# A change to a kernel

A Trainium2 kernel in raw Bass. Each change is traced through the code before it is run; then its result is given, and at the end why.

## The inputs

From the reference program:

~~~python
D_MODEL = 1024
BATCH = 1
SEQ = 512
DEPTH = 2
HEAD_DIM = 64
A_HEADS = 6
A_PAIRS = ((128, 1), (512, 4), (2048, 16))
B_HEADS = 4
B_QK_DIM = 32
B_V_DIM = 2 * B_QK_DIM
C_HEADS = 6
C_Q_LORA = 256
C_KV_LORA = 128
C_NOPE = 64
C_ROPE = 32
C_V = 64
ROPE_THETA = 10000.0
MIX_WIDTH = (A_HEADS + B_HEADS + C_HEADS) * HEAD_DIM
A_COLS = 3 * A_HEADS * HEAD_DIM
B_COLS = B_HEADS * (2 * 2 * B_QK_DIM + B_V_DIM)
C_COLS = C_Q_LORA + C_KV_LORA + C_ROPE
IN_COLS = A_COLS + B_COLS + C_COLS
NUM_BUCKETS = 32
MAX_DISTANCE = 2048
BIAS_HEADS = A_HEADS + B_HEADS
FF_DIM = -(-8 * D_MODEL // (3 * 256)) * 256
Q_BLOCK = 128
DEEPNORM_ALPHA = (2 * DEPTH) ** 0.25
DEEPNORM_BETA = (8 * DEPTH) ** -0.25
LN_EPS = 1e-5
LATENT_EPS = 1e-6
SUBLN_EPS = 1e-5
DEPTH_2 = 1
GRID_W = 64
CTX_LEN = 256
RET_HEADS = 4
RET_QK_DIM = 256
RET_V_DIM = 512
RET_CHUNK = 128
CONV_DIM = D_MODEL
CONV_WIDTH = 31
D_FF = 2816
ROPE_BASE = 10000.0
EPS = 1e-6
N_MOD = 9
RET_QK_W = RET_HEADS * RET_QK_DIM
def setup_inputs(seed=0):
    out = dict(first_inputs(seed))
    for name, value in second_inputs(seed + 1).items():
        if name != "x":
            out[name + "_2"] = value
    return out
def setup_inputs(seed=0):
    import zlib
    import numpy as np
    out = dict(_drawn_inputs(seed))
    spreads = {}
    factors = {'q_norm_g': 6.09, 'kv_norm_g': 3.589}
    for name, (base, spread) in spreads.items():
        noise = np.random.default_rng([zlib.crc32(name.encode()), seed]).standard_normal(out[name].shape)
        drawn = base * np.exp(spread * noise) if base else spread * noise
        out[name] = __import__('jax').numpy.asarray(drawn.astype(out[name].dtype))
    for name, factor in factors.items():
        out[name] = (out[name] * factor).astype(out[name].dtype)
    return out
~~~

## The kernel

This version passes the check below. Parts that the changes do not touch are left out, as marked.

~~~python
import math
from contextlib import ExitStack
import numpy as np
import concourse.bass as bass
from concourse import mybir
F32 = mybir.dt.float32
F32R = mybir.dt.float32r
ALU = mybir.AluOpType
ACT = mybir.ActivationFunctionType
ADD, SUB, MUL, MAX, MIN = ALU.add, ALU.subtract, ALU.mult, ALU.max, ALU.min
D = 1024
S = 512
SC = 256
DEPTH = 2
FF = 2816
ALPHA = (2 * DEPTH) ** 0.25
HIDDEN = [range(0, 6), range(6, 12), range(12, 17), range(17, 22)]
# ... lines 18 to 24 stand in the diff
VOFF = {}
NVEC = 0
for _name, _n in VECS:
    VOFF[_name] = NVEC
    NVEC += _n
def cols(first, n):
    return [range(first + 128 * i, first + 128 * i + 128) for i in range(n)]
def weight_plan():
# ... lines 33 to 49 stand in the diff
        t = cols(0, 6)
        for i in range(3):
            panel(("qkA", i), "w_in", l, range(8), t[2 * i:2 * i + 2])
# ... lines 53 to 69 left out
        vn = []
        for h in range(0, 6, 2):
            vn.append(list(range(128 * h + 64, 128 * h + 128)) + list(range(128 * h + 192, 128 * h + 256)))
# ... lines 73 to 81 stand in the diff
        for i in range(2):
            panel(("v", h, i), "w_in_2", 0, range(4 * i, 4 * i + 4), cols(2048 + 512 * h, 4))
        panel(("cv", 2 * h), "w_in_2", 0, range(8), [cols(6144 + 256 * h, 1)[0], cols(7168 + 256 * h, 1)[0]])
# ... lines 85 to 91 left out
    for f in range(0, 8, 2):
        panel(("gb", f), "w_in_2", 0, range(8), cols(9216 + 128 * f, 2))
    for f in range(0, 8, 2):
# ... lines 95 to 101 stand in the diff
        assert p["blocks"] <= 16
        p["at"] = at
        at += p["blocks"] * 128 * 128
    return plan, at
def lay_weights(inputs):
    plan, size = weight_plan()
    out = np.zeros(size, np.float32)
    for p in plan:
        srcs = p["src"] if isinstance(p["src"], tuple) else (p["src"],) * len(p["tiles"])
        view = out[p["at"]:p["at"] + p["blocks"] * 16384].reshape(128, len(p["ks"]), len(p["tiles"]), 128)
        k0, nk = p["ks"][0], len(p["ks"])
        for t, (src, cs) in enumerate(zip(srcs, p["tiles"])):
            w = inputs[src][p["layer"]][128 * k0:128 * (k0 + nk)]
            pad = sum(c < 0 for c in cs)
            if isinstance(cs, range):
                part = w[:, cs[0]:cs[-1] + 1]
            else:
                part = w[:, np.asarray(cs[pad:])]
# ... lines 120 to 158 left out
class Lane:
    def __init__(self, sem):
        self.sem, self.n, self.ops, self.seen = sem, 0, [], {}
    def wait(self, tokens):
        for t in tokens:
            if t is None or t == ():
                continue
            if isinstance(t, list):
                self.wait(t)
            elif self.seen.get(id(t[0]), 0) < t[1]:
                self.seen[id(t[0])] = t[1]
                self.ops.append(("wait", t[0], t[1]))
    def run(self, op, w, signal=True):
        self.wait(w)
# ... lines 173 to 176 left out
        self.ops.append(("op", op, self.sem, 1))
        return (self.sem, self.n)
    def last(self):
        return (self.sem, self.n)
    def replay(self, eng):
        for o in self.ops:
            if o[0] == "wait":
# ... lines 184 to 188 left out
class Slot:
    def __init__(self, ap):
        self.ap, self.tokens, self.taken = ap, [], False
    @property
    def free(self):
        return self.tokens
    @free.setter
    def free(self, tokens):
        self.tokens, self.taken = tokens, False
class Ring:
    def __init__(self, slots):
        self.slots, self.i = [x if isinstance(x, Slot) else Slot(x) for x in slots], 0
    def next(self):
        for _ in self.slots:
            s = self.slots[self.i % len(self.slots)]
            self.i += 1
            if not s.taken:
                break
        assert not s.taken
        s.taken = True
        return s
def build(nc, a, out, stop=None):
    plan, _ = weight_plan()
# ... lines 212 to 214 left out
    with ctx:
        def sb(name, shape, kb, dt=F32):
            return nc.alloc_sbuf_tensor_at(name, shape, dt, offset=base + int(kb * KB))
        def sem(name):
            return ctx.enter_context(nc.semaphore(name))
        PE, AC, VE, GP, SP = (Lane(sem("s_" + n)) for n in ("pe", "act", "dve", "pool", "sp"))
        banks = [ctx.enter_context(nc.psum_tensor(f"ps{i}", [128, 512], F32)) for i in range(8)]
        PB = Ring([b[:, :] for b in banks[:4]])
        OB = Ring([b[:, :] for b in banks[4:]])
        AB = Ring(PB.slots + OB.slots[:2])
        ZB = Ring(OB.slots[2:])
        def act(o, i, func, w, scale=1.0, bias=0.0, accum=None):
            if accum is None:
                return AC.run(lambda e: e.activation(o, i, func, bias=bias, scale=scale), w)
            return AC.run(lambda e: e.activation(o, i, func, bias=bias, scale=scale, accum_out=accum), w)
        def copy(L, o, i, w):
            if L is AC:
                return act(o, i, ACT.Copy, w)
            return L.run(lambda e: e.tensor_copy(o, i), w)
        def tt(o, x, y, op, w, L=VE):
            return L.run(lambda e: e.tensor_tensor(o, x, y, op), w)
        def ts(o, x, s1, op0, w, s2=None, op1=None, L=VE):
            if op1 is None:
                return L.run(lambda e: e.tensor_scalar(o, x, s1, None, op0), w)
            return L.run(lambda e: e.tensor_scalar(o, x, s1, s2, op0, op1), w)
        def stt(o, x, s, y, op0, op1, w):
            return VE.run(lambda e: e.scalar_tensor_tensor(out=o, in0=x, scalar=s, in1=y, op0=op0, op1=op1), w)
        def recip(o, i, w):
            return VE.run(lambda e: e.reciprocal(o, i), w)
        def mm(o, l, r, start, stop, w=(), signal=False):
            return PE.run(lambda e: e.matmul(o, l, r, start=start, stop=stop), w, signal)
        def mm3(o, l, r, start, stop, w=(), signal=False):
            mm(o, l[0], r[0], start, False, w)
            mm(o, l[0], r[1], False, False)
            return mm(o, l[1], r[0], False, stop, signal=signal)
        def dma(L, o, i, w, s, n):
            L.wait(w)
            L.ops.append(("op", lambda e: e.dma_start(o, i), s, 16))
            return (s, 16 * n)
        def raw(ap):
            return ap.bitcast(F32)
        def split(o, i, w):
            t = copy(AC, o[0], i, w)
            return tt(o[1], i, raw(o[0]), SUB, [t, w])
# ... lines 259 to 264 left out
        X = sb("X", [128, 8, 512], 48)
        A1 = (sb("A1h", [128, 8, 512], 64, F32R), sb("A1l", [128, 8, 512], 80, F32R))
        mats = sb("mats", [128, 512], 96)
        ident, flip, ones, half = (mats[:, 128 * i:128 * i + 128] for i in range(4))
        vec = sb("vec", [128, NVEC], 98)
        small = sb("small", [128, 416], 100)
        R = 101.75
        def v(name, i=0, n=1):
            return vec[:, VOFF[name] + i:VOFF[name] + i + n]
        sm_at = [0]
        def sm(n=1):
            sm_at[0] += n
            assert sm_at[0] <= 416
            return small[:, sm_at[0] - n:sm_at[0]]
        s_ld = [sem(f"s_ld{i}") for i in range(12)]
        s_w = [sem(f"s_w{i}") for i in range(2)]
# ... lines 281 to 285 left out
        stream = [p for p in plan if not p["raw"]]
        mods = [p for p in plan if p["raw"]]
        made = []
        def w_panel(q, buf, slot, s, n):
            w = q["blocks"] * 128
            src = bass.AP(wd.tensor, q["at"], [[w, 128], [1, w]])
            p = Panel()
            p.load = dma(SP, buf[:, 0:w], src, slot.free, s, n)
            p.n, p.nt, p.key, p.raw, p.buf = w, len(q["tiles"]), q["key"], q["raw"], buf
            return p
# ... lines 296 to 310 left out
        at = [0]
        def w_take(key):
            i = at[0]
            at[0] += 1
            assert stream[i]["key"] == key, (stream[i]["key"], key)
            w_prep(i)
            w_prep(i + 1)
            return made[i]
        def w_block(p, k, t, n=1):
            o = (k * p.nt + t) * 128
            if p.raw:
                return p.buf[:, o:o + 128 * n]
            return whi[p.i % 2][:, o:o + 128 * n], wlo[p.i % 2][:, o:o + 128 * n]
        def w_done(p, tok):
            hl[p.i % 2].free = [tok]
            w_load(p.i + 2)
        class Op:
            def __init__(self, pair, n):
                self.pair, self.n, self.tok = pair, n, [None] * 32
                self.read = []
            def at(self, k, lo=0, hi=None):
                hi = self.n if hi is None else hi
                return self.pair[0][:, k, lo:hi], self.pair[1][:, k, lo:hi]
        def product(bank, p, t, op, k0=0, w=(), cs=None):
            nk = p.n // 128 // p.nt
            o = bank.ap[:, 0:op.n] if cs is None else bank.ap[:, cs:cs + op.n]
            tok = None
            for k in range(nk):
                tok = mm3(o, w_block(p, k, t), op.at(k0 + k), k == 0, k == nk - 1,
                          [p.ready, bank.free, op.tok[k0 + k], w] if k == 0 else [op.tok[k0 + k]], k == nk - 1)
            return tok
        def product2(p, op, tiles=(0, 1), order=None):
            order = list(range(p.n // 128 // p.nt)) if order is None else order
            bs = [PB.next() for _ in tiles]
            toks = [None, None]
            for n, k in enumerate(order):
                for i, t in enumerate(tiles):
                    b, last = bs[i], n == len(order) - 1
                    toks[i] = mm3(b.ap[:, 0:op.n], w_block(p, k, t), op.at(k), n == 0, last,
                                  [p.ready, b.free if n == 0 else None, op.tok[k]], last)
            return bs, toks
        def tokens(p, accs, op, k0, k1, cstart):
            tok = None
            for k in range(k0, k1):
                for st, b in enumerate(accs):
                    n = 128 * p.nt
# ... lines 357 to 363 stand in the diff
            return dma(GP, o, i, [], s_ld[nld[0] - 1], 1)
        w_load(0)
        s_x = [sem(f"s_x{i}") for i in range(4)]
# ... lines 367 to 370 left out
        T0 = R + 22
# ... lines 372 to 375 left out
        t_mats = ld(mats[:, :], a["mats"])
        t_vec = ld(vec[:, :], a["vec"])
# ... lines 378 to 383 left out
        eps5, eps6, warm = sm(), sm(), sm()
# ... lines 385 to 388 left out
        for l in range(DEPTH):
# ... lines 390 to 395 left out
            t_nlam.append(ts(nl, df, -LAM_INIT[l], ADD, [t]))
            nlam.append(nl)
            t_sbl.append(ts(sg, v("subln", l), 1.0 - LAM_INIT[l], MUL, [t_vec]))
# ... lines 399 to 410 stand in the diff
        hk = sb("hk", [128, 10, 512], T0 + 18)
        for i in range(2):
            b = PB.next()
# ... lines 414 to 416 left out
        s_g = sem("s_g")
# ... lines 418 to 420 left out
        t_tb = [None] * 10 + [t_caus]
# ... lines 422 to 428 left out
        TMP = None
        RS = None
        def scratch(kb, name):
            nonlocal TMP, RS
            T = sb("tmp_" + name, [128, 4, 512], kb)
            TMP = Ring([T[:, i, :] for i in range(3)])
            RS = Slot(T[:, 3, :])
            hand_over()
            for s in TMP.slots + [RS]:
                s.free = [fence]
        fence = []
        def hand_over():
# ... lines 441 to 456 stand in the diff
                for _ in range(n):
                    c, s_, tok, q = self.wait.pop(0)
                    self.t = mm(self.b.ap[:, 0:self.n], ones, s_, c == 0, c == self.nch - 1,
                                [self.b.free if c == 0 else None, tok, t_mats], True)
# ... lines 461 to 466 stand in the diff
            b = (bank or PB).next()
            t = None
            for i, s in enumerate(srcs):
# ... lines 470 to 472 left out
        def square_sum(srcs, toks, n, lhs=None, bank=None):
# ... lines 474 to 481 left out
            return b, t
        def rstd(b, t, n, count, eps):
            act(warm, eps5, ACT.Sqrt, [t_e5])
# ... lines 485 to 515 stand in the diff
                ta = stt(q.ap[:, 0:n], src[:, c, 0:n], sc(c), RS.ap[:, 0:n], MUL, MUL, [t, t_sc, q.free])
                if sh is None:
                    op.tok[c] = split(op.at(c), q.ap[:, 0:n], [ta, w])
                else:
# ... lines 520 to 613 stand in the diff
                    for op, hid, add in streams:
                        bs, tb_ = product2(p, hid)
                        for i in range(2):
# ... lines 617 to 631 left out
        VC = sb("VC", [128, 4, 384], 64)
        LQ = (sb("LQh", [128, 2, 512], T0 + 30, F32R), sb("LQl", [128, 2, 512], T0 + 34, F32R))
        LK = (sb("LKh", [128, 1, 512], T0 + 38, F32R), sb("LKl", [128, 1, 512], T0 + 40, F32R))
        KR = sb("KR", [128, 512], T0 + 42)
        PP = sb("PP", [128, 4, 512], T0 + 44)
        PT = sb("PT", [128, 2, 13, 128], T0 + 52)
        HA = sb("HA", [128, 3, 512], T0 + 65)
        LR = HA[:, 1:3, :]
        HID = (sb("HIDh", [128, 6, 512], T0, F32R), sb("HIDl", [128, 6, 512], T0 + 12, F32R))
# ... lines 641 to 646 stand in the diff
            opA1.tok[c] = split(opA1.at(c), X[:, c, :], [x_tok[c]])
        evac_flip = [0]
        def copy_out(o, i, w):
# ... lines 650 to 653 left out
        for l in range(DEPTH):
# ... lines 655 to 666 left out
            for n in range(3):
                p = w_take(("qkA", n))
                bs, tb_ = product2(p, opA1)
# ... lines 670 to 684 left out
            def scores(qk, i):
                qap, kap, toks = qk
# ... lines 687 to 869 left out
            t_qc, t_kc, t_vc = [None] * 6, [None] * 6, [None] * 4
            def kcol(h):
                return KC[h // 3][:, h % 3, :]
            def third_kind():
                p = w_take(("uq",))
                sc = 96 ** -0.5
                for h in range(6):
# ... lines 877 to 881 left out
                    tv = stt(q2.ap[64:96, :], b.ap[64:96, :], -sc, rope[64:96, 0, :], MUL, MUL, [t, ta, q2.free])
# ... lines 883 to 898 left out
                for s4 in range(4):
# ... lines 900 to 902 left out
                    t_vc[s4] = copy_out(VC[:, s4, :], b.ap[:, 0:384], [t, over])
                    b.free = [t_vc[s4]]
                    yield
# ... lines 906 to 918 stand in the diff
                for i in range(2):
                    b, t = bs[i], tb_[i]
                    xt_[f + i] = stt(X[:, f + i, :], X[:, f + i, :], ALPHA, b.ap, MUL, ADD, [t, x_tok[f + i]])
                    b.free = [xt_[f + i]]
                    total.push(f + i, xt_[f + i])
# ... lines 924 to 934 stand in the diff
                    op.tok[c] = split_plus(op.at(c), q.ap, v("ln", g0 + 8 + c), [ta, read])
                    q.free = [op.tok[c]]
# ... lines 937 to 943 stand in the diff
            sil = Ring([SIL[:, i, :] for i in range(2)])
            for s_ in sil.slots:
                s_.free = [fence]
            acc_tok = list(h_tok)
            def add_first(f, b, t, g):
                if g == 0:
                    acc_tok[f] = stt(X[:, f, :], X[:, f, :], ALPHA, b.ap, MUL, ADD, [t, acc_tok[f], opN.tok[f]])
# ... lines 951 to 983 stand in the diff
            t = tt(la, la, dec, MAX, [t])
            t = act(la, la, ACT.Exp, [t], scale=-1.0)
            t = ts(lb, la, 2.0, ADD, [t])
# ... lines 987 to 993 left out
            t = tt(lc, lc, la, MUL, [t])
            tmn = ts(ld_, dec, 0.0, MIN, [t_vec])
            t = stt(lg, lc, -2.0, ld_, MUL, ADD, [t, tmn])
# ... lines 997 to 1019 stand in the diff
                xa[f] = stt(X[:, f, :], b.ap, gain[:, f:f + 1], X[:, f, :], MUL, ADD, [t, xa[f], tg])
                return xa[f]
# ... lines 1022 to 1035 stand in the diff
            for s_ in TMP.slots + [RS]:
                s_.free = [fence, t_spill]
            O_ = sb("O_", [128, 4, 512], 48)
            DT = sb("DT", [128, 896], R)
            DC = sb("DC", [128, 640], R + 3.5)
            YR = sb("YR", [128, 8, 512], R + 24)
# ... lines 1042 to 1052 left out
            XT = sb("XT", [128, 896], R + 100.25)
            RP = sb("RP", [128, 144], R + 103.75)
            s_c2 = sem("s_c2")
# ... lines 1056 to 1066 left out
            s_cv = [sem(f"s_cv{i}") for i in range(2)]
            t_cv = [None] * 8
# ... lines 1069 to 1120 left out
            for h in range(HEADS):
# ... lines 1122 to 1219 left out
                for c in range(4):
# ... lines 1221 to 1224 left out
                    tv = tt(q.ap, q.ap, O_[:, c, :], MUL, [ta, t_o[c]])
# ... lines 1226 to 1257 left out
            SGB = sb("SGB", [128, 8, 512], R + 40)
            CV = sb("CV", [128, 8, 512], R + 56)
            YO = (sb("YOh", [128, 8, 512], R + 72, F32R), sb("YOl", [128, 8, 512], R + 88, F32R))
            scratch(R, "d")
            for s_ in TMP.slots + [RS]:
                s_.free = [fence]
            s_cr = sem("s_cr")
            t_cvr = dma(GP, CV[:, :, :], a["scv"], [t_cv, fence], s_cr, 1)
# ... lines 1266 to 1287 stand in the diff
                for i in range(2):
                    b, t = bs[i], tb_[i]
                    c = f + i
# ... lines 1291 to 1316 stand in the diff
            s_out = sem("s_out")
            t_fin = [dma(SP, out[:, c, :], X[:, c, :], [x_tok[c]], s_out, c + 1) for c in range(8)][-1]
        SP.wait([t_fin])
        block = ctx.enter_context(nc.Block())
        @block.sync
        def _(eng):
            SP.replay(eng)
        @block.gpsimd
        def _(eng):
            GP.replay(eng)
        @block.scalar
        def _(eng):
            AC.replay(eng)
        @block.tensor
        def _(eng):
            PE.replay(eng)
        @block.vector
        def _(eng):
# ... lines 1335 to 1340 left out
    def put(name, cols_, at=0):
# ... lines 1342 to 1349 left out
    for name, src, n in (("nf1", "norm_ffn1_2", 8), ("nmix", "norm_mix_2", 8), ("nf2", "norm_ffn2_2", 8),
                         ("gn", "ret_gn_w_2", 16), ("convb", "conv_b_2", 8), ("clnw", "conv_ln_w_2", 8),
                         ("clnb", "conv_ln_b_2", 8)):
# ... lines 1353 to 1365 left out
def kernel(**inputs):
# ... lines 1367 to 1373 left out
    aps["scv"] = nc.dram_tensor("scv", (128, 8, 512), F32).ap()
# ... lines 1375 to 1379 left out
~~~

## The check

Each version is built for the chip and then run in the instruction-level simulator with its race detector on. The run must end, and the outputs must be finite and agree with the reference within bounds. A version can fail by a data race, a semaphore race, a deadlock, NaN or inf, wrong values, a read of memory that it has not written, or a refusal by the build. The simulator fills memory that was never written with NaN and refuses most reads of bytes that still belong to an earlier tile.

## Change 1, to the kernel above

~~~diff
--- before.py
+++ after.py
@@ -18,7 +18,8 @@
 CONV_W = 31
 HEADS = 4
 NEG = 1e30
-FILL_A, FILL_B = 1.6, 0.9
+FILL_A, FILL_B, FILL_C = 1.6, 0.9, 1.8
+MODS_C, MODS_0 = 48, 16
 LAM_INIT = [0.8 - 0.6 * math.exp(-0.3 * l) for l in range(DEPTH)]
 VECS = [("bmod", 72), ("ln", 64), ("qg", 4), ("kvg", 2), ("subln", 2), ("nf1", 8), ("nmix", 8), ("nf2", 8),
         ("fin", 8), ("gn", 16), ("convw", 8 * CONV_W), ("convb", 8), ("clnw", 8), ("clnb", 8), ("decay", 8)]
@@ -33,17 +34,12 @@
     plan = []
     def panel(key, src, layer, ks, tiles, raw=False):
         plan.append({"key": key, "src": src, "layer": layer, "ks": list(ks), "tiles": tiles, "raw": raw})
-    mod = [0]
-    def mod_panel():
-        if mod[0] < 36:
-            panel(("mod", mod[0]), "w_mod_2", 0, range(8), cols(256 * mod[0], 2), raw=True)
-            mod[0] += 1
-    def ffn(name, gate, up, down, layer, gcol, ucol, mods):
+    for m in range(36):
+        panel(("mod", m), "w_mod_2", 0, range(8), cols(256 * m, 2), raw=True)
+    def ffn(name, gate, up, down, layer, gcol, ucol):
         for g, js in enumerate(HIDDEN):
             for j in js:
                 panel((name, "gu", j), (gate, up), layer, range(8), [cols(gcol + 128 * j, 1)[0], cols(ucol + 128 * j, 1)[0]])
-                if mods:
-                    mod_panel()
             for f in range(0, 8, 2):
                 panel((name, "down", g, f), down, layer, js, cols(128 * f, 2))
     for l in range(DEPTH):
@@ -73,9 +69,8 @@
         panel(("ukv",), "w_ukv", l, range(1), kn + vn)
         for f in range(0, 8, 2):
             panel(("wo", f), "w_o", l, range(8), cols(128 * f, 2))
-        ffn(("ffn", l), "w_gate", "w_up", "w_down", l, 0, 0, True)
-    assert mod[0] == 36
-    ffn(("ffn1",), "w_ffn1_in_2", "w_ffn1_in_2", "w_ffn1_out_2", 0, 0, FF, False)
+        ffn(("ffn", l), "w_gate", "w_up", "w_down", l, 0, 0)
+    ffn(("ffn1",), "w_ffn1_in_2", "w_ffn1_in_2", "w_ffn1_out_2", 0, 0, FF)
     for h in range(HEADS):
         panel(("q", h), "w_in_2", 0, range(8), cols(256 * h, 2))
         panel(("k", h), "w_in_2", 0, range(8), cols(1024 + 256 * h, 2))
@@ -95,7 +90,7 @@
         panel(("co", f), "w_conv_out_2", 0, range(8), cols(128 * f, 2))
     for f in range(0, 8, 2):
         panel(("wout", f), "w_out_2", 0, range(8), cols(128 * f, 2))
-    ffn(("ffn2",), "w_ffn2_in_2", "w_ffn2_in_2", "w_ffn2_out_2", 0, 0, FF, False)
+    ffn(("ffn2",), "w_ffn2_in_2", "w_ffn2_in_2", "w_ffn2_out_2", 0, 0, FF)
     at = 0
     for p in plan:
         p["blocks"] = len(p["ks"]) * len(p["tiles"])
@@ -357,7 +352,6 @@
                     tok = mm3(b.ap[:, 0:n], op.at(k, 128 * st, 128 * st + 128), w_block(p, k - k0, 0, p.nt),
                               k == 0, k == 7, [p.ready, b.free if k == 0 else None, op.tok[k]], k == k1 - 1)
             return tok
-        bg = []
         nld = [0]
         def ld(o, i):
             nld[0] += 1
@@ -399,12 +393,7 @@
             sbl.append(sg)
         csil = sm(16)
         t_csil = act(csil, cc, ACT.Silu, [t_cc])
-        cs4 = sb("cs4", [128, 8, 4], 100 + 1.625, F32R)
         csv = csil.rearrange("p (k n) -> p k n", n=2)
-        t_ = copy(VE, cs4[:, :, 0:2], csv, [t_csil])
-        t_cs4 = tt(cs4[:, :, 2:4], csv, raw(cs4[:, :, 0:2]), SUB, [t_])
-        sum4 = sm(2)
-        t_sum4 = tt(sum4[0:4, :], ident[0:4, 0:2], ident[0:4, 2:4], ADD, [t_mats])
         MOD = sm(144)
         t_mod = [None] * 36
         grow = sb("grow", [10, 640], T0 + 49)
@@ -441,16 +430,33 @@
             nonlocal fence
             fence = [PE.last(), AC.last(), VE.last(), GP.last()]
         class Stat:
-            def __init__(self, n, nch, square, src, ring=None, lag=2):
-                self.lag = lag
-                self.n, self.nch, self.square, self.src, self.wait, self.b = n, nch, square, src, [], (ring or OB).next()
+            def __init__(self, n, nch, square, src, ring=None, lag=2, acc=None):
+                self.lag, self.acc = lag, acc
+                self.n, self.nch, self.square, self.src, self.wait = n, nch, square, src, []
+                self.b = None if acc else (ring or OB).next()
+                self.ta = None
             def push(self, c, tok):
+                n = self.n
+                if self.acc:
+                    o = self.acc.ap[:, 0:n]
+                    if self.square and c == 0:
+                        self.ta = act(o, self.src(c), ACT.Square, [tok, self.acc.free])
+                    elif self.square:
+                        q = TMP.next()
+                        t = act(q.ap[:, 0:n], self.src(c), ACT.Square, [tok, q.free])
+                        self.ta = tt(o, o, q.ap[:, 0:n], ADD, [self.ta, t], L=GP)
+                        q.free = [self.ta]
+                    elif c == 0:
+                        self.ta = tok
+                    else:
+                        self.ta = tt(o, self.src(0) if c == 1 else o, self.src(c), ADD, [self.ta, tok, self.acc.free], L=GP)
+                    return
                 if len(self.wait) >= self.lag:
                     self.flush(1)
                 if self.square:
                     q = TMP.next()
-                    ta = act(q.ap[:, 0:self.n], self.src(c), ACT.Square, [tok, q.free])
-                    self.wait.append((c, q.ap[:, 0:self.n], ta, q))
+                    ta = act(q.ap[:, 0:n], self.src(c), ACT.Square, [tok, q.free])
+                    self.wait.append((c, q.ap[:, 0:n], ta, q))
                 else:
                     self.wait.append((c, self.src(c), tok, None))
             def flush(self, n):
@@ -461,6 +467,11 @@
                     if q is not None:
                         q.free = [self.t]
             def done(self):
+                if self.acc:
+                    self.b = OB.next()
+                    self.t = mm(self.b.ap[:, 0:self.n], ones, self.acc.ap[:, 0:self.n], True, True,
+                                [self.b.free, self.ta, t_mats], True)
+                    self.acc.free = [self.t]
                 self.flush(len(self.wait))
                 return self.b, self.t
         def col_sum(srcs, toks, n, lhs=None, bank=None):
@@ -485,31 +496,37 @@
             t = act(RS.ap[:, 0:n], b.ap[:, 0:n], ACT.Sqrt, [t, RS.free, t_e5, t_e6], scale=1.0 / count, bias=eps)
             b.free = [t]
             return recip(RS.ap[:, 0:n], RS.ap[:, 0:n], [t])
-        def layer_norm(src, nch, n, toks, eps, emit, total=None):
+        def layer_norm(src, nch, n, toks, eps, emit, total=None, gap=None):
             cnt = 128 * nch
             if total is None:
                 total = Stat(n, nch, False, lambda c: src[:, c, 0:n])
                 for c in range(nch):
                     total.push(c, toks[c])
             b, t = total.done()
+            if gap:
+                gap(2)
             sq = Stat(n, nch, True, lambda c: src[:, c, 0:n])
             for c in range(nch):
                 tc = stt(src[:, c, 0:n], b.ap[:, 0:n], -1.0 / cnt, src[:, c, 0:n], MUL, ADD, [t, toks[c]])
                 sq.push(c, tc)
             b.free = [tc]
             b, t = sq.done()
+            if gap:
+                gap(4)
             t = rstd(b, t, n, cnt, eps)
             last = None
             for c in range(nch):
                 last = emit(c, t)
             RS.free = [VE.last()]
             return last
-        def rms_mod(src, op, nch, n, toks, eps, sc, sh, w=(), t_sc=None, total=None):
+        def rms_mod(src, op, nch, n, toks, eps, sc, sh, w=(), t_sc=None, total=None, gap=None):
             if total is None:
                 total = Stat(n, nch, True, lambda c: src[:, c, 0:n])
                 for c in range(nch):
                     total.push(c, toks[c])
             b, t = total.done()
+            if gap:
+                gap(5)
             t = rstd(b, t, n, 128 * nch, eps)
             for c in range(nch):
                 q = TMP.next()
@@ -520,94 +537,102 @@
                     op.tok[c] = split_plus(op.at(c), q.ap[:, 0:n], sh(c), [ta, w])
                 q.free = [op.tok[c]]
             RS.free = [VE.last()]
-        mod_at, mod_made = [0], []
+        mod_made = []
         s_md = [sem(f"s_md{i}") for i in range(2)]
-        mraw, mhl = [Slot(None), Slot(None)], Slot(None)
+        mraw = [Slot(None), Slot(None)]
         MW = [sb(f"MW{i}", [128, 2048], T0 + 28 + 8 * i) for i in range(2)]
-        MH = (sb("MWh", [128, 2048], T0 + 44, F32R), sb("MWl", [128, 2048], T0 + 52, F32R))
-        def mod_load(limit):
+        mrow = Ring([sb(f"mrow{i}", [2, 256], T0 + 63 + i)[:, :] for i in range(2)])
+        mod_limit, mod_n, mod_wait = [0], [0], []
+        def mod_load():
             m = len(mod_made)
-            if m < limit:
-                p = w_panel(mods[m], MW[m % 2], mraw[m % 2], s_md[m % 2], m // 2 + 1)
-                mod_made.append(p)
-        def mod_prep(m, limit):
-            if m < limit:
-                h = copy(AC, MH[0][:, :], MW[m % 2][:, :], [mod_made[m].load, mhl.free])
-                t = tt(MH[1][:, :], MW[m % 2][:, :], raw(MH[0][:, :]), SUB, [h, mod_made[m].load, mhl.free])
-                mod_made[m].ready = t
-                mraw[m % 2].free = [t]
-                mod_load(limit)
-        def mod_begin(limit):
-            mraw[0].free, mraw[1].free, mhl.free = [fence], [fence], [fence]
-            for r in mrow.slots:
-                r.free = [fence]
-            mod_load(limit)
-            mod_load(limit)
-            mod_prep(mod_at[0], limit)
-        def mod_step(limit):
-            m = mod_at[0]
-            if m >= limit:
-                return
-            p = mod_made[m]
-            b = PB.next()
-            t = None
-            for k in range(8):
-                for part in MH:
-                    t = mm(b.ap[0:4, 0:256], cs4[:, k, :], part[:, 256 * k:256 * k + 256],
-                           k == 0 and part is MH[0], k == 7 and part is MH[1], [p.ready, b.free, t_cs4], k == 7)
-            mhl.free = [t]
-            mod_at[0] += 1
-            r = mrow.next()
-            r.free = [copy(AC, r.ap, b.ap[0:4, 0:256], [t, r.free])]
-            b.free = r.free
-            mod_prep(m + 1, limit)
-            mod_turn()
-            mod_wait.append((m, r, r.free))
-            if mod_at[0] == limit:
-                mod_turn()
-        mrow = Ring([sb(f"mrow{i}", [4, 256], T0 + 60 + i)[:, :] for i in range(2)])
-        mod_wait = []
+            if m < mod_limit[0]:
+                mod_made.append(w_panel(mods[m], MW[m % 2], mraw[m % 2], s_md[m % 2], m // 2 + 1))
+        def mod_begin(limit, guard):
+            mod_limit[0] = limit
+            for s_ in mraw + mrow.slots:
+                s_.free = [guard]
+            mod_load()
+            mod_load()
         def mod_turn():
             if not mod_wait:
                 return
             m, r, tr = mod_wait.pop(0)
-            b = PB.next()
+            b = AB.next()
             for tl in range(2):
-                t = mm(b.ap[:, 2 * tl:2 * tl + 2], r.ap[:, 128 * tl:128 * tl + 128], sum4[0:4, :], True, True,
-                       [tr, b.free, t_sum4], tl == 1)
+                t = mm(b.ap[:, 2 * tl:2 * tl + 2], r.ap[:, 128 * tl:128 * tl + 128], ident[0:2, 0:2], True, True,
+                       [tr, b.free, t_mats], tl == 1)
             r.free = [t]
             for tl in range(2):
                 d = MOD[:, 4 * m + 2 * tl:4 * m + 2 * tl + 2]
                 t_mod[m] = ts(d, b.ap[:, 2 * tl:2 * tl + 2], v("bmod", 2 * m + tl), ADD, [t, t_vec])
             b.free = [t_mod[m]]
+        def mod_parts():
+            for m in range(36):
+                p = mod_made[m]
+                b = AB.next()
+                for k in range(8):
+                    t = mm(b.ap[0:2, 0:256], csv[:, k, :], p.buf[:, 256 * k:256 * k + 256], k == 0, k == 7,
+                           [p.load, b.free, t_csil], k == 7)
+                    if k % 2 and k < 7:
+                        yield
+                mraw[m % 2].free = [t]
+                mod_turn()
+                r = mrow.next()
+                tr = copy(VE, r.ap, b.ap[0:2, 0:256], [t, r.free])
+                b.free = [tr]
+                mod_wait.append((m, r, tr))
+                mod_n[0] = m + 1
+                mod_load()
+                yield
+        mod_gen = mod_parts()
+        def mod_fill(n=4 * 36):
+            for _ in range(n):
+                if mod_n[0] >= mod_limit[0]:
+                    break
+                next(mod_gen)
+            if mod_n[0] >= mod_limit[0]:
+                mod_turn()
+        def mod_filler(n):
+            for _ in range(n):
+                mod_fill(1)
+                yield
         def mod(i, c, who):
             k = 2 * (8 * i + c) + who
             return MOD[:, k:k + 1]
-        def ffn(name, streams, silu_tmp, limit=0, last=None):
+        def gated(p, stream, jj, silu_tmp):
+            op, hid, add = stream
+            n = op.n
+            if n == 512:
+                (bg_, bu), (t1, t2) = product2(p, op)
+                gate, up = bg_.ap, bu.ap
+            else:
+                bg_ = bu = PB.next()
+                for i in range(2):
+                    for k in range(8):
+                        t1 = mm3(bg_.ap[:, 256 * i:256 * i + n], w_block(p, k, i), op.at(k), k == 0, k == 7,
+                                 [p.ready, bg_.free, op.tok[k]], k == 7)
+                        if k % 2:
+                            yield
+                t2 = t1
+                gate, up = bg_.ap[:, 0:n], bg_.ap[:, 256:256 + n]
+            q = silu_tmp.next()
+            ta = act(q.ap[:, 0:n], gate, ACT.Silu, [t1, q.free])
+            tv = tt(q.ap[:, 0:n], q.ap[:, 0:n], up, MUL, [ta, t2])
+            bg_.free, bu.free = [tv], [tv]
+            hid.tok[jj] = split(hid.at(jj), q.ap[:, 0:n], [tv, hid.read])
+            q.free = [hid.tok[jj]]
+            yield
+        def ffn(name, streams, silu_tmp, last=None, early=(), between=None):
             for g, js in enumerate(HIDDEN):
+                if g == 2 and between:
+                    between()
                 for jj, j in enumerate(js):
-                    p = w_take((name, "gu", j))
-                    tail = None
-                    for op, hid, add in streams:
-                        n = op.n
-                        if n == 512:
-                            (bg_, bu), (t1, t2) = product2(p, op)
-                            gate, up = bg_.ap, bu.ap
-                        else:
-                            bg_ = bu = PB.next()
-                            t1 = product(bg_, p, 0, op, cs=0)
-                            t2 = product(bg_, p, 1, op, cs=256, w=[t1])
-                            t1 = t2
-                            gate, up = bg_.ap[:, 0:n], bg_.ap[:, 256:256 + n]
-                        tail = t2
-                        q = silu_tmp.next()
-                        ta = act(q.ap[:, 0:n], gate, ACT.Silu, [t1, q.free])
-                        tv = tt(q.ap[:, 0:n], q.ap[:, 0:n], up, MUL, [ta, t2])
-                        bg_.free, bu.free = [tv], [tv]
-                        hid.tok[jj] = split(hid.at(jj), q.ap[:, 0:n], [tv, hid.read])
-                        q.free = [hid.tok[jj]]
-                    w_done(p, tail)
-                    mod_step(limit)
+                    done = j < len(early)
+                    p = early[j] if done else w_take((name, "gu", j))
+                    for stream in streams[:1] if done else streams:
+                        for _ in gated(p, stream, jj, silu_tmp):
+                            pass
+                    w_done(p, PE.last())
                 for f in range(0, 8, 2):
                     p = w_take((name, "down", g, f))
                     t = None
@@ -641,6 +666,35 @@
         SIL = sb("SIL", [128, 2, 512], T0 + 24)
         scratch(T0 + 71, "a")
         nm, le, rl = sm(24), sm(24), sm(24)
+        HC = sb("HC", [128, 8, 256], R)
+        HIDC = (sb("HIDCh", [128, 6, 256], R + 8, F32R), sb("HIDCl", [128, 6, 256], R + 14, F32R))
+        HIDM = (sb("HIDMh", [128, 6, 512], R + 24, F32R), sb("HIDMl", [128, 6, 512], R + 36, F32R))
+        UC1 = (sb("UC1h", [128, 8, 256], R + 66, F32R), sb("UC1l", [128, 8, 256], R + 74, F32R))
+        SIL2 = sb("SIL2", [128, 2, 512], R + 82)
+        opC, hidm, hidc = Op(UC1, 256), Op(HIDM, 512), Op(HIDC, 256)
+        s_hc = sem("s_hc")
+        MODv = MOD.rearrange("p (i c w) -> p i c w", c=8, w=2)
+        m1, m1c, m2, m2c, m3, g1, g1c, g3 = (sm(8) for _ in range(8))
+        def t_m(i):
+            return t_mod[4 * i:4 * i + 4]
+        def scaled(o, name, i, who):
+            return stt(o, MODv[:, i, :, who], 1.0, v(name, 0, 8), ADD, MUL, [t_m(i), t_vec])
+        def halved(o, i, who):
+            return ts(o, MODv[:, i, :, who], 0.5, MUL, [t_m(i)])
+        def col(ap):
+            return lambda c: ap[:, c:c + 1]
+        def context():
+            rms_mod(HC, opC, 8, 256, [t_hc] * 8, eps6, col(m1c), lambda c: mod(0, c, 1), w=[fence], t_sc=[t1b, t_m(0)])
+        def early_context():
+            for jj in range(2):
+                early.append(w_take((("ffn1",), "gu", jj)))
+                yield from gated(early[jj], (opC, hidc, None), jj, sil)
+        def gap(n):
+            for i in range(n):
+                if i % 3 == 2:
+                    mod_fill(1)
+                else:
+                    next(fill, None)
         opA1 = Op(A1, 512)
         x_tok = list(t_x)
         for c in range(8):
@@ -906,13 +960,14 @@
                 w_done(p, t)
             attend([[(mrows(QB, h, m), mrows(KB_, h, m), [t_qb[h // 2], t_kb[h // 2]]) for m in range(2)] for h in range(4)],
                    VB, t_vb, lambda h: (6 + h, t_tb[6 + h]), sub_norm, third_kind(), FILL_B)
+            mod_begin((MODS_0, 36)[l], [PE.last(), AC.last(), VE.last(), GP.last()])
             attend([[(QC[:, h, :], kcol(h), [t_qc[h], t_kc[h]])] for h in range(6)],
-                   VC, t_vc, lambda h: (10, t_tb[10]), to_heads)
+                   VC, t_vc, lambda h: (10, t_tb[10]), to_heads, mod_filler(MODS_C), FILL_C)
             t = PE.last()
             for c in range(3):
                 opH.tok[c] = split(opH.at(c), HA[:, c, :], [ha_tok[c], t])
             xt_ = [None] * 8
-            total = Stat(512, 8, False, lambda c: X[:, c, :])
+            total = Stat(512, 8, False, lambda c: X[:, c, :], acc=RS)
             for f in range(0, 8, 2):
                 p = w_take(("wo", f))
                 bs, tb_ = product2(p, opH, order=[3, 4, 5, 6, 7, 0, 1, 2])
@@ -924,11 +979,12 @@
                 w_done(p, t)
             t_heads_read = t
             opN = Op(A1, 512)
-            def ln_emit(g0, op, toks, read):
+            def ln_emit(g0, op, toks, read, push=None):
                 def emit(c, t):
                     if op is None:
                         ta = stt(X[:, c, :], X[:, c, :], v("ln", g0 + c), RS.ap, MUL, MUL, [t, t_vec])
-                        toks[c] = ts(X[:, c, :], X[:, c, :], v("ln", g0 + 8 + c), ADD, [ta])
+                        toks[c] = act(X[:, c, :], X[:, c, :], ACT.Identity, [ta, t_vec], bias=v("ln", g0 + 8 + c))
+                        push(c, toks[c])
                         return
                     q = TMP.next()
                     ta = stt(q.ap, X[:, c, :], v("ln", g0 + c), RS.ap, MUL, MUL, [t, t_vec, q.free])
@@ -937,7 +993,7 @@
                     toks[c] = tt(X[:, c, :], raw(op.at(c)[0]), raw(op.at(c)[1]), ADD, [op.tok[c]], L=GP)
                 return emit
             h_tok = [None] * 8
-            layer_norm(X, 8, 512, xt_, eps5, ln_emit(32 * l, opN, h_tok, [t_heads_read]), total)
+            layer_norm(X, 8, 512, xt_, eps5, ln_emit(32 * l, opN, h_tok, [t_heads_read]), total, mod_fill)
             hand_over()
             hid = Op(HID, 512)
             hid.read = [fence]
@@ -951,33 +1007,29 @@
                 else:
                     acc_tok[f] = tt(X[:, f, :], X[:, f, :], b.ap, ADD, [t, acc_tok[f]])
                 return acc_tok[f]
-            limit = (22, 36)[l]
-            mod_begin(limit)
-            total = Stat(512, 8, False, lambda c: X[:, c, :])
-            ffn(("ffn", l), [(opN, hid, add_first)], sil, limit, {512: total.push})
+            total = Stat(512, 8, False, lambda c: X[:, c, :], acc=RS)
+            if l + 1 == DEPTH:
+                t_hc = dma(GP, HC[:, :, :], a["ctxT"], [fence], s_hc, 1)
+                t1b, t1a = scaled(m1c, "nf1", 1, 1), scaled(m1, "nf1", 1, 0)
+            ffn(("ffn", l), [(opN, hid, add_first)], sil, {512: total.push}, between=context if l + 1 == DEPTH else None)
             x_tok = [None] * 8
             if l + 1 < DEPTH:
                 opA1 = Op(A1, 512)
-                layer_norm(X, 8, 512, acc_tok, eps5, ln_emit(32 * l + 16, opA1, x_tok, [PE.last()]), total)
+                layer_norm(X, 8, 512, acc_tok, eps5, ln_emit(32 * l + 16, opA1, x_tok, [PE.last()]), total, mod_fill)
+                mod_fill()
             else:
-                layer_norm(X, 8, 512, acc_tok, eps5, ln_emit(32 * l + 16, None, x_tok, None), total)
+                sil = Ring([SIL2[:, i, :] for i in range(2)])
+                for s_ in sil.slots:
+                    s_.free = [fence]
+                hidc.read = [fence]
+                early = []
+                fill = early_context()
+                tot_x = Stat(512, 8, True, lambda c: X[:, c, :], lag=2)
+                layer_norm(X, 8, 512, acc_tok, eps5, ln_emit(32 * l + 16, None, x_tok, None, tot_x.push), total, gap)
         if stop == 1:
             s_out = sem("s_out")
             t_fin = dma(SP, out, X[:, :, :], [x_tok], s_out, 1)
         else:
-            MODv = MOD.rearrange("p (i c w) -> p i c w", c=8, w=2)
-            t_m = list(t_mod)
-            def scaled(name, i, who):
-                o = sm(8)
-                return o, stt(o, MODv[:, i, :, who], 1.0, v(name, 0, 8), ADD, MUL, [t_m, t_vec])
-            def halved(i, who):
-                o = sm(8)
-                return o, ts(o, MODv[:, i, :, who], 0.5, MUL, [t_m])
-            def col(ap):
-                return lambda c: ap[:, c:c + 1]
-            (m1, t1a), (m1c, t1b), (m2, t2a), (m2c, t2b), (m3, t3a) = (
-                scaled("nf1", 1, 0), scaled("nf1", 1, 1), scaled("nmix", 4, 0), scaled("nmix", 4, 1), scaled("nf2", 7, 0))
-            (g1, t1c), (g1c, t1d), (g3, t3b) = halved(2, 0), halved(2, 1), halved(8, 0)
             dec = v("decay", 0, 8)
             la, lb, lc, ld_, lg, nlg, b256, b512 = (sm(8) for _ in range(8))
             t = ts(la, dec, -1.0, MUL, [t_vec])
@@ -997,23 +1049,16 @@
             t = ts(nlg, lg, -1.0, MUL, [t])
             ts(b256, lg, 256.0, MUL, [t])
             t_lg = ts(b512, lg, 512.0, MUL, [t])
-            scratch(R + 92, "b")
-            HC = sb("HC", [128, 8, 256], R)
-            UC = (sb("UCh", [128, 8, 256], R + 8, F32R), sb("UCl", [128, 8, 256], R + 16, F32R))
-            HIDM = (sb("HIDMh", [128, 6, 512], R + 24, F32R), sb("HIDMl", [128, 6, 512], R + 36, F32R))
-            HIDC = (sb("HIDCh", [128, 6, 256], R + 48, F32R), sb("HIDCl", [128, 6, 256], R + 54, F32R))
-            SIL2 = sb("SIL2", [128, 2, 512], R + 60)
-            s_hc = sem("s_hc")
-            t_hc = dma(GP, HC[:, :, :], a["ctxT"], [fence], s_hc, 1)
             opX = Op(A1, 512)
-            opC = Op(UC, 256)
-            rms_mod(X, opX, 8, 512, x_tok, eps6, col(m1), lambda c: mod(0, c, 0), w=[PE.last()], t_sc=[t1a, t_m])
-            rms_mod(HC, opC, 8, 256, [t_hc] * 8, eps6, col(m1c), lambda c: mod(0, c, 1), w=[fence], t_sc=[t1b, t_m])
-            hidm, hidc = Op(HIDM, 512), Op(HIDC, 256)
-            hidm.read, hidc.read = [fence], [fence]
-            sil = Ring([SIL2[:, i, :] for i in range(2)])
-            for s_ in sil.slots:
-                s_.free = [fence]
+            rms_mod(X, opX, 8, 512, x_tok, eps6, col(m1), lambda c: mod(0, c, 0), w=[PE.last()], t_sc=[t1a, t_m(0)],
+                    total=tot_x, gap=gap)
+            mod_fill()
+            for _ in fill:
+                pass
+            hand_over()
+            t1c, t1d, t3b = halved(g1, 2, 0), halved(g1c, 2, 1), halved(g3, 8, 0)
+            t2a, t2b, t3a = scaled(m2, "nmix", 4, 0), scaled(m2c, "nmix", 4, 1), scaled(m3, "nf2", 7, 0)
+            hidm.read = [fence]
             xa = list(x_tok)
             ca = [t_hc] * 8
             def add_x(f, b, t, g, gain, tg):
@@ -1022,14 +1067,15 @@
             def add_c(f, b, t, g):
                 ca[f] = stt(HC[:, f, :], b.ap[:, 0:256], g1c[:, f:f + 1], HC[:, f, :], MUL, ADD, [t, ca[f], t1d])
                 return ca[f]
-            tot_x = Stat(512, 8, True, lambda c: X[:, c, :], lag=1)
+            tot_x = Stat(512, 8, True, lambda c: X[:, c, :], acc=RS)
             tot_c = Stat(256, 8, True, lambda c: HC[:, c, :], lag=1)
-            ffn(("ffn1",), [(opX, hidm, lambda f, b, t, g: add_x(f, b, t, g, g1, t1c)), (opC, hidc, add_c)], sil, 0,
-                {512: tot_x.push, 256: tot_c.push})
+            ffn(("ffn1",), [(opX, hidm, lambda f, b, t, g: add_x(f, b, t, g, g1, t1c)), (opC, hidc, add_c)], sil,
+                {512: tot_x.push, 256: tot_c.push}, early)
             read1 = PE.last()
+            UC = (sb("UCh", [128, 8, 256], R + 8, F32R), sb("UCl", [128, 8, 256], R + 16, F32R))
             opU, opUC = Op(A1, 512), Op(UC, 256)
-            rms_mod(X, opU, 8, 512, xa, eps6, col(m2), lambda c: mod(3, c, 0), w=[read1], t_sc=[t2a, t_m], total=tot_x)
-            rms_mod(HC, opUC, 8, 256, ca, eps6, col(m2c), lambda c: mod(3, c, 1), w=[read1], t_sc=[t2b, t_m], total=tot_c)
+            rms_mod(X, opU, 8, 512, xa, eps6, col(m2), lambda c: mod(3, c, 0), w=[read1], t_sc=[t2a, t_m(3)], total=tot_x)
+            rms_mod(HC, opUC, 8, 256, ca, eps6, col(m2c), lambda c: mod(3, c, 1), w=[read1], t_sc=[t2b, t_m(3)], total=tot_c)
             s_sx = sem("s_sx")
             t_spill = dma(GP, a["sx"], X[:, :, :], [xa], s_sx, 1)
             scratch(56, "c")
@@ -1266,22 +1312,31 @@
             s_xr = sem("s_xr")
             t_xr = dma(GP, X[:, :, :], a["sx"], [t_spill, fence], s_xr, 1)
             t_sg = [None] * 8
-            for f in range(0, 8, 2):
-                p = w_take(("gb", f))
-                for i in range(2):
-                    b = PB.next()
-                    t = product(b, p, i, opU)
-                    t_sg[f + i] = act(SGB[:, f + i, :], b.ap, ACT.Sigmoid, [t, fence, t_cv])
-                    b.free = [t_sg[f + i]]
-                w_done(p, t)
-            t_u = t
-            opCv = Op(A1, 512)
+            gb_at = [0]
+            def gate_b(n=2):
+                f = gb_at[0]
+                if f < 8:
+                    gb_at[0] += 2
+                    p = w_take(("gb", f))
+                    bs, tb_ = product2(p, opU)
+                    for i in range(2):
+                        b, t = bs[i], tb_[i]
+                        t_sg[f + i] = act(SGB[:, f + i, :], b.ap, ACT.Sigmoid, [t, fence, t_cv])
+                        b.free = [t_sg[f + i]]
+                    w_done(p, t)
+            opCv = Op(YO, 512)
             def conv_norm(c, t):
                 ta = stt(CV[:, c, :], CV[:, c, :], v("clnw", c), RS.ap, MUL, MUL, [t, t_vec])
                 ta = act(CV[:, c, :], CV[:, c, :], ACT.Silu, [ta, t_vec], bias=v("clnb", c))
-                opCv.tok[c] = split(opCv.at(c), CV[:, c, :], [ta, t_u])
-            layer_norm(CV, 8, 512, [t_cvr] * 8, eps6, conv_norm)
-            opY = Op(YO, 512)
+                opCv.tok[c] = split(opCv.at(c), CV[:, c, :], [ta, fence])
+            gate_b()
+            total = Stat(512, 8, False, lambda c: CV[:, c, :], acc=RS)
+            for c in range(8):
+                total.push(c, t_cvr)
+            gate_b()
+            layer_norm(CV, 8, 512, [t_cvr] * 8, eps6, conv_norm, total, gate_b)
+            t_u = PE.last()
+            opY = Op(A1, 512)
             for f in range(0, 8, 2):
                 p = w_take(("co", f))
                 bs, tb_ = product2(p, opCv)
@@ -1291,26 +1346,28 @@
                     tv = tt(SGB[:, c, :], SGB[:, c, :], b.ap, MUL, [t, t_sg[c]])
                     b.free = [tv]
                     tv = tt(YR[:, c, :], YR[:, c, :], SGB[:, c, :], ADD, [tv, yr_tok[c]])
-                    opY.tok[c] = split(opY.at(c), YR[:, c, :], [tv, fence])
+                    opY.tok[c] = split(opY.at(c), YR[:, c, :], [tv, t_u])
                 w_done(p, t)
             xa = [t_xr] * 8
+            tot_x = Stat(512, 8, True, lambda c: X[:, c, :], acc=RS)
             for f in range(0, 8, 2):
                 p = w_take(("wout", f))
                 bs, tb_ = product2(p, opY)
                 for i in range(2):
                     b, t = bs[i], tb_[i]
-                    xa[f + i] = stt(X[:, f + i, :], b.ap, mod(5, f + i, 0), X[:, f + i, :], MUL, ADD, [t, t_xr, t_m])
+                    xa[f + i] = stt(X[:, f + i, :], b.ap, mod(5, f + i, 0), X[:, f + i, :], MUL, ADD, [t, t_xr, t_m(5)])
                     b.free = [xa[f + i]]
+                    tot_x.push(f + i, xa[f + i])
                 w_done(p, t)
-            scratch(R + 92, "e")
+            hand_over()
             opX = Op(A1, 512)
-            rms_mod(X, opX, 8, 512, xa, eps6, col(m3), lambda c: mod(6, c, 0), w=[PE.last()], t_sc=[t3a, t_m])
-            hidm = Op(HIDM, 512)
+            rms_mod(X, opX, 8, 512, xa, eps6, col(m3), lambda c: mod(6, c, 0), w=[PE.last()], t_sc=[t3a, t_m(6)], total=tot_x)
             hidm.read = [fence]
+            sil = Ring([SIL2[:, i, :] for i in range(2)])
             for s_ in sil.slots:
                 s_.free = [fence]
-            total = Stat(512, 8, True, lambda c: X[:, c, :])
-            ffn(("ffn2",), [(opX, hidm, lambda f, b, t, g: add_x(f, b, t, g, g3, t3b))], sil, 0, {512: total.push})
+            total = Stat(512, 8, True, lambda c: X[:, c, :], acc=RS)
+            ffn(("ffn2",), [(opX, hidm, lambda f, b, t, g: add_x(f, b, t, g, g3, t3b))], sil, {512: total.push})
             b, t = total.done()
             t = rstd(b, t, 512, 1024, eps6)
             x_tok = [stt(X[:, c, :], X[:, c, :], v("fin", c), RS.ap, MUL, MUL, [t, t_vec]) for c in range(8)]
~~~

### Trace

1. Diff in order.
- Constants `FILL_C`, `MODS_C, MODS_0`; all 36 mod panels are raw and listed first in the plan.
- `bg`, `cs4`, `sum4` go.
- `Stat` gains `acc`: sums kept in SBUF on GP, one matmul in `done`.
- `layer_norm` and `rms_mod` gain `gap` hooks.
- Mod production becomes a generator: plain fp32 matmuls from `MW` (T0+28, T0+36) into a 2-row result, `mrow` moved from T0+60+i to T0+63+i, banks from `AB`.
- `gated` becomes a generator; `ffn` gains `early` and `between`.
- `HC`, `HIDC`, `HIDM`, `UC1`, `SIL2` are placed before the layer loop.
- `mod_begin` moves before the third `attend`, with `mod_filler(MODS_C)` as its side work.
- The final layer norm of layer 1 runs context work in its gaps.
- `conv_norm` writes `YO`, `opY` uses `A1`; later `Stat`s use `RS`.

2. `Stat` with `acc=RS`. For sums, trip c=0 only stores the token, c=1 writes RS from src(0)+src(1) waiting `acc.free` and `self.ta`, c=7 adds in place. For squares, c=0 writes RS after `acc.free`. Does `rstd` then overwrite RS before the ones-matmul reads it? `done` sets `self.acc.free = [self.t]` and `rstd` waits `[t, RS.free, ...]`. Closed. All operands are SBUF, so GP is legal for them.

3. `context` runs at g == 2 of the layer-1 ffn and uses RS. Do pushes of `total` already hold RS? The push for the last group comes with g == 3; the `last` handling is in partly omitted lines, but a sum over an unfinished X would be wrong in the old code as well, and its dict is unchanged. RS is then freed by `VE.last()`, which c=1 waits on. Closed as far as printed.

4. Mod indices. Layer 0 limit 16 gives m = 0..15, MOD columns 0..63. `t_m(0)` and `t_m(1)` need m = 0..7, so m1, m1c and `mod(0, c, 1)` are written before use. Each panel costs four generator steps (yields at k=1, 3, 5 and the end). `MODS_C` = 48 covers 12 panels; layer 0 finishes with `mod_fill()`, layer 1 reaches 28 in the attend, then six steps in the first norm, then the final `mod_fill()` reaches 36. `t_m(8)` uses 32..35. Closed.

5. Matmul shapes. `csv[:, k, :]` is [128, 2] against [128, 256], output [2, 256] in one bank. The turn uses K = 2, M = 128, N = 2 with `ident[0:2, 0:2]`. Both operands are fp32. The second `start=True` of the turn clears bits only; by the Trainium skill's PSUM page data stay, and columns 0:2 are complete. Closed.

6. Early context panels. `w_take` for gu 0 prepares i and i+1; for gu 1 it calls `w_prep(i + 2)`, whose hi/lo buffer is that of gu 0, still needed by the main stream. Is it overwritten? `w_load(i + 2)` comes only from `w_done` of gu 0, later, so panel i+2 is not made yet. What `w_prep` does with an unmade panel is in lines left out. Open, not counted.

7. Space of the new early tensors, relative to R with T0 = R+22: HC 0..8, HIDC 8..20, HIDM 24..48, MW 50..66, UC1 66..82, SIL2 82..86, mrow0 85..86, mrow1 86..87. `SIL2[:, 1, :]` is 84..86, so it overlaps mrow0 in columns 256:512. Does it collide? Early work has n = 256 and touches only 84..85. The first 512-wide use is in ffn1, whose ACT op waits a PE token issued after the last turn read mrow0. PE completes matmuls in order per the Trainium skill's TensorE page. Closed.

8. Region of `MW` during the third attend: T0+28..T0+44. LQ is T0+30..38, LK T0+38..42, KR T0+42..44. These feed `third_kind`, which is the side work of the preceding attend. `mod_begin` guards with `[PE.last(), AC.last(), VE.last(), GP.last()]`, and both `mraw` and `mrow` slots take it. Closed for printed names; QC and KC placement is left out.

9. Region of `mrow` in the same attend: T0+63..T0+65. `PT = sb("PT", [128, 2, 13, 128], T0 + 52)` takes 2·13·128·4 = 13312 bytes, exactly 13 KiB, so T0+52..T0+65. The second half begins at T0+58.5; blocks are 0.5 KiB. mrow0 covers blocks 9 and 10, mrow1 blocks 11 and 12, on partitions 0 and 1. Is PT in use then? It holds attention work data, and 512 causal positions in 128-blocks need 1+2+3+4 = 10 blocks per head, so at least block 9 is reached in a packed order; 13 entries also fit an order 3k+i, which reaches 9 and 12. The body of `attend` is left out, but PT has no other evident consumer.

10. Is there an order? Old code: `mod_begin` waited on a fence after all attends of its layer, so T0+60 was dead PT. New code: the guard covers work before the third attend only. Panel m=0: `tr = copy(VE, r.ap, b.ap[0:2, 0:256], [t, r.free])`, with t the mod matmul. Nothing in that list names a PT reader or writer of the current head. Earlier PE reads of PT are covered through t; PE reads issued afterwards, and evacuations into PT on ACT that PE has not waited for, are not. Panels m=1..11 repeat this over six heads, alternating slots. Unordered accesses to the same bytes follow, with corrupted probabilities on two rows besides.

11. Tail swap. `YO` written by `conv_norm` waits fence; `opY` in `A1` waits `t_u = PE.last()` after all gates, since `gate_b` runs twice before and twice in the norm, f = 0, 2, 4, 6. Closed.

12. Weighing. Strongest is the overlap of `mrow` with the live upper part of PT in the third attend, met already in layer 0. The unseen `w_prep` guard comes later. The forecast is an unordered access to shared SBUF; wrong values would be the secondary form.

Verdict before the run: it fails with a data race (chance of passing: 23 in 100).

### Result

The version read memory that it had not written, or went out of bounds.

~~~text
RuntimeError: Attempt to read data for sbuf tensor mrow1_73 (id: 30) accessed memory that's potentially conflicting with
  - PT_90 (line 212, 
~~~

## Trying a fix

Steps 9 and 10 found it. `mrow1_73`, id 30, is read by the turn matmul inside `PT_90`. Line 212, where the message is cut, is `sb`'s `return`. Moving `mod_begin` set it off. The repair produces columns directly, needing no row space and also clearing step 7's `SIL2` overlap.

~~~diff
--- before.py
+++ after.py
@@ -542,6 +542,5 @@
         mraw = [Slot(None), Slot(None)]
         MW = [sb(f"MW{i}", [128, 2048], T0 + 28 + 8 * i) for i in range(2)]
-        mrow = Ring([sb(f"mrow{i}", [2, 256], T0 + 63 + i)[:, :] for i in range(2)])
-        mod_limit, mod_n, mod_wait = [0], [0], []
+        mod_limit, mod_n = [0], [0]
         def mod_load():
             m = len(mod_made)
@@ -550,36 +549,25 @@
         def mod_begin(limit, guard):
             mod_limit[0] = limit
-            for s_ in mraw + mrow.slots:
+            for s_ in mraw:
                 s_.free = [guard]
             mod_load()
             mod_load()
-        def mod_turn():
-            if not mod_wait:
-                return
-            m, r, tr = mod_wait.pop(0)
-            b = AB.next()
-            for tl in range(2):
-                t = mm(b.ap[:, 2 * tl:2 * tl + 2], r.ap[:, 128 * tl:128 * tl + 128], ident[0:2, 0:2], True, True,
-                       [tr, b.free, t_mats], tl == 1)
-            r.free = [t]
-            for tl in range(2):
-                d = MOD[:, 4 * m + 2 * tl:4 * m + 2 * tl + 2]
-                t_mod[m] = ts(d, b.ap[:, 2 * tl:2 * tl + 2], v("bmod", 2 * m + tl), ADD, [t, t_vec])
-            b.free = [t_mod[m]]
         def mod_parts():
             for m in range(36):
                 p = mod_made[m]
                 b = AB.next()
-                for k in range(8):
-                    t = mm(b.ap[0:2, 0:256], csv[:, k, :], p.buf[:, 256 * k:256 * k + 256], k == 0, k == 7,
-                           [p.load, b.free, t_csil], k == 7)
-                    if k % 2 and k < 7:
-                        yield
+                for tl in range(2):
+                    for k in range(8):
+                        o = 256 * k + 128 * tl
+                        end = tl == 1 and k == 7
+                        t = mm(b.ap[:, 2 * tl:2 * tl + 2], p.buf[:, o:o + 128], csv[:, k, :], k == 0, k == 7,
+                               [p.load, b.free, t_csil], end)
+                        if k % 4 == 3 and not end:
+                            yield
                 mraw[m % 2].free = [t]
-                mod_turn()
-                r = mrow.next()
-                tr = copy(VE, r.ap, b.ap[0:2, 0:256], [t, r.free])
-                b.free = [tr]
-                mod_wait.append((m, r, tr))
+                for tl in range(2):
+                    d = MOD[:, 4 * m + 2 * tl:4 * m + 2 * tl + 2]
+                    t_mod[m] = ts(d, b.ap[:, 2 * tl:2 * tl + 2], v("bmod", 2 * m + tl), ADD, [t, t_vec])
+                b.free = [t_mod[m]]
                 mod_n[0] = m + 1
                 mod_load()
@@ -591,6 +579,4 @@
                     break
                 next(mod_gen)
-            if mod_n[0] >= mod_limit[0]:
-                mod_turn()
         def mod_filler(n):
             for _ in range(n):
~~~

No SBUF row remains to collide with `PT`. Each panel still takes four generator steps, so 48 steps still finish 12 panels. The first tile's sums are complete before the second tile's `start` clears the bank's bits. `AB` is asked for one bank per panel instead of two. What could still fail is the early placement of `MW` beside `QC` and `KC`, whose addresses are not printed, or a later overlap that this fault hid. Chance of passing: 72 in 100.

The patched version passed the check.

The run confirms that without a shared row the check passes; `MW` beside `QC` and `KC` raised no refusal. The patched version was not run on a chip. The patch cures the fault, since no modulation row occupies `PT`. It gives up the two-row form: in each panel, sixteen two-column matmuls replace eight of 256 columns plus the two of the turn. The removal of the `SIL2` overlap was not tested alone.

## Why change 1 failed

The deciding rule is the check's ban on most reads of bytes that hold another tile's data; the overlap itself comes from the code. Before the change, `mrow` at T0+60..62 also lay inside PT, but `mod_begin` ran only after all attends of its layer, behind `[fence]`. The guard now taken before the third `attend` orders none of that attend's PT traffic.

On a chip, not run, modulation rows or attention data on partitions 0 and 1 could be corrupted, because `mrow` and `PT` share those bytes while both are in use.

The trace in hindsight. Steps 9 and 10 reached the right bytes. The miss is in the choice of outcome. Step 10's last sentence begins "Unordered accesses to the same bytes follow", and step 12 turns that into a data race without asking which check speaks first when two differently named allocations share bytes. The statement of the check already said that most reads of bytes belonging to another tile are refused. `mod_turn` reads `r.ap` one panel after it was written, likely with PT traffic of the attend between, and that fits this refusal directly.

Step 9 also supported the use of the high blocks by guessing a causal packing ("1+2+3+4 = 10 blocks per head"), which no printed line gives. The 13 allocated blocks and the message's naming of PT are firmer ground. Step 10 likewise puts the evacuations into PT on ACT; the lines that would show this are left out. Step 6 left `w_prep` open; those lines are the same in the patched version, which passed.

To carry over. When background work is moved into a phase with fixed-address buffers, compare each of its buffers in bytes with those live in that phase. If two names overlap, follow a write, the other name's write and the read back, and expect the ownership check as well as the race detector.
